# A change to a kernel

A Trainium2 kernel in Tile. Each change is traced through the code before it is run; then its result is given, and at the end why.

## The inputs

From the reference program:

~~~python
D_MODEL = 2048
BATCH = 1
SEQ = 256
DEPTH = 1
DEC_BATCH = 8
DEC_SEQ = 8
PAST_LEN = 2048
PAGE_SIZE = 128
W_A = D_MODEL // 2
HEAD_A = 64
H_A = W_A // HEAD_A
LORA_W = 64
LORA_A = 64
W_B = D_MODEL // 2
DK_B = 128
H_B = W_B // DK_B
DV_B = W_B // H_B
SHIFT_W = 3 * W_A + LORA_W + LORA_A
OFF_ZA = SHIFT_W
OFF_QB = OFF_ZA + W_A
OFF_FB = OFF_QB + W_B
OFF_IB = OFF_FB + W_B
OFF_ZB = OFF_IB + W_B
OFF_GA = OFF_ZB + W_B
OFF_GB = OFF_GA + D_MODEL
P_TOTAL = OFF_GB + D_MODEL
GLA_CHUNK = 16
NORM_EPS = 1e-6
GN_EPS = 64e-5
MAX_INPUT_GATE = 1.0 - 1e-6
kernel_name = "rwkv7_hgrn2_gated_hybrid_step"
_drawn_inputs = setup_inputs
def setup_inputs(seed: int = 0) -> dict:
    key = jax.random.key(seed)
    ks = jax.random.split(key, 24)
    f32 = jnp.float32
    def nrm(k, shape, s):
        return jax.random.normal(k, shape, f32) * s
    return {
        "x_prompt": nrm(ks[0], (BATCH, SEQ, D_MODEL), 1.0),
        "x_sample": nrm(ks[1], (DEC_BATCH, DEC_SEQ, D_MODEL), 1.0),
        "state_rwkv": nrm(ks[2], (DEPTH, DEC_BATCH, H_A, HEAD_A, HEAD_A), 0.3),
        "state_hgrn": nrm(ks[3], (DEPTH, DEC_BATCH, H_B, DK_B, DV_B), 0.3),
        "state_shift": nrm(ks[4], (DEPTH, DEC_BATCH, SHIFT_W), 1.0),
        "norm_g": 1.0 + nrm(ks[5], (DEPTH, D_MODEL), 0.05),
        "w_in": nrm(ks[6], (DEPTH, D_MODEL, P_TOTAL), D_MODEL ** -0.5),
        "shift_mu": jax.random.uniform(ks[7], (DEPTH, SHIFT_W), f32),
        "rwkv_w0": -0.5 + nrm(ks[8], (DEPTH, W_A), 0.5),
        "rwkv_w2": nrm(ks[9], (DEPTH, LORA_W, W_A), 0.5 * LORA_W ** -0.5),
        "rwkv_a0": nrm(ks[10], (DEPTH, W_A), 0.1),
        "rwkv_a2": nrm(ks[11], (DEPTH, LORA_A, W_A), 0.5 * LORA_A ** -0.5),
        "rwkv_k_k": 0.85 + nrm(ks[12], (DEPTH, W_A), 0.05),
        "rwkv_k_a": 1.0 + nrm(ks[13], (DEPTH, W_A), 0.05),
        "rwkv_r_k": nrm(ks[14], (DEPTH, H_A, HEAD_A), 0.1),
        "rwkv_ln_w": 1.0 + nrm(ks[15], (DEPTH, W_A), 0.05),
        "rwkv_ln_b": nrm(ks[16], (DEPTH, W_A), 0.01),
        "hgrn_lb_logits": nrm(ks[17], (DEPTH, W_B), 0.1),
        "hgrn_norm_g": 1.0 + nrm(ks[18], (DEPTH, DV_B), 0.05),
        "proj_a": nrm(ks[19], (DEPTH, W_A, D_MODEL), W_A ** -0.5),
        "proj_b": nrm(ks[20], (DEPTH, W_B, D_MODEL), W_B ** -0.5),
        "w_out": nrm(ks[21], (DEPTH, D_MODEL, D_MODEL), D_MODEL ** -0.5),
        "final_norm_g": 1.0 + nrm(ks[22], (D_MODEL,), 0.05),
    }
def setup_inputs(seed=0):
    import zlib
    import numpy as np
    out = dict(_drawn_inputs(seed))
    spreads = {}
    factors = {'state_hgrn': 5.254,
     'rwkv_k_k': 22.469,
     'rwkv_ln_w': 3.862,
     'rwkv_ln_b': 36.145,
     'hgrn_norm_g': 4.028}
    for name, (base, spread) in spreads.items():
        noise = np.random.default_rng([zlib.crc32(name.encode()), seed]).standard_normal(out[name].shape)
        drawn = base * np.exp(spread * noise) if base else spread * noise
        out[name] = __import__('jax').numpy.asarray(drawn.astype(out[name].dtype))
    for name, factor in factors.items():
        out[name] = (out[name] * factor).astype(out[name].dtype)
    return out
~~~

## The kernel

This version passes the check below. Parts that the changes do not touch are left out, as marked.

~~~python
import math
from contextlib import ExitStack
import concourse.bass as bass
import concourse.tile as tile
from concourse import mybir
from concourse.masks import make_identity
from concourse._compat import with_exitstack
F32 = mybir.dt.float32
F32R = mybir.dt.float32r
U8 = mybir.dt.uint8
AF = mybir.ActivationFunctionType
ALU = mybir.AluOpType
PSUM = bass.MemoryType.PSUM
D = 2048
NP_ = 256
NS = 64
NT = NP_ + NS
NSEQ = 8
LS = 8
KT = D // 128
W_A = 1024
W_B = 1024
SHIFT_W = 3200
OFF_WD = 3072
OFF_ZA = 3200
OFF_QB = OFF_ZA + W_A
OFF_FB = OFF_QB + W_B
OFF_IB = OFF_FB + W_B
OFF_ZB = OFF_IB + W_B
OFF_GA = OFF_ZB + W_B
OFF_GB = OFF_GA + D
NORM_EPS = 1e-6
GN_EPS = 64e-5
MAX_GATE = 1.0 - 1e-6
C0 = math.exp(-0.5)
EXP_LN_SET = 6
NFILL = 4
BUFS = {"r": 1, "k": 1, "v": 1, "za": 2, "q": 2, "f": 2, "i": 1, "zb": 1}
class Op:
    __slots__ = ("eng", "fn", "args", "kw", "cost", "lat", "uses", "mode", "passes", "cols", "stream",
                 "succ", "npred", "ready", "rank", "block", "margin", "wait", "port", "hold", "dma", "n", "group")
def span_of(ap):
    dims = [tuple(x) for x in ap.ap]
    step, n = dims[0]
    p0, off = divmod(ap.offset, step)
    cols = {off}
    for st, cnt in dims[1:]:
        if st:
            cols = {c + st * j for c in cols for j in range(cnt)}
    m = 0
    for c in cols:
        m |= 1 << c
    return ap.tensor.name, p0, p0 + n, m
class Recorder:
    APART, MARGIN, WAIT, OVER = 10, 250, 6000, 130
    LAT = {"PE": 215, "V": 45, "S": 45, "G": 80, "Y": 0}
    def __init__(self, engines, is_big):
        self.real, self.ops, self.spans, self.is_big = engines, [], {}, is_big
        self.block, self.wait, self.group = None, 0, None
    def proxy(self, eng):
        rec, real = self, self.real[eng]
        class Proxy:
            def __getattr__(self, name):
                return lambda *a, **k: rec.add(eng, name, getattr(real, name), a, k)
        return Proxy()
    def add(self, eng, name, fn, args, kw):
        o = Op()
        o.eng, o.fn, o.args, o.kw, o.n = eng, fn, args, kw, len(self.ops)
        aps = [x for x in (*args, *kw.values()) if hasattr(x, "start_partition")]
        out = aps[0]
        free = 1
        for d in out.shape[1:]:
            free *= d
        o.uses = []
        for j, x in enumerate(aps):
            t_ = x.tensor
            if "DRam" in type(t_).__name__:
                continue
            key = (t_.name, x.offset, tuple(map(tuple, x.ap)))
            if key not in self.spans:
                self.spans[key] = span_of(x)
            o.uses.append((*self.spans[key], j == 0, bass.MemoryType.PSUM in str(x.space)))
        o.lat = self.LAT[eng]
        o.dma = "dma" in name
        o.mode = None
        o.block, o.group = self.block, self.group
        o.margin, o.wait = 0, self.wait
        two = sum(bass.MemoryType.PSUM not in str(x.space) for x in aps[1:] if tuple(x.shape[1:]) != (1,)) > 1
        o.hold = two and eng in "VG"
        o.port = two and eng == "V" or eng == "G" and "dma" not in name
        if eng == "PE":
            lhs, rhs = aps[1], aps[2]
# ... lines 93 to 110 left out
        elif eng == "V":
# ... lines 112 to 117 left out
            if name == "tensor_tensor_scan":
                o.cost = 2 * free / 0.96 + 157
        elif eng == "S":
            o.cost = (150 if name == "copy" else 200) + free / 1.2
            if name == "copy" and not o.uses[1][5]:
                o.cost += 40
            if any(tuple(x.shape[1:]) == (1,) and free > 1 for x in aps[1:]):
                o.cost += 60
        elif eng == "G":
            o.cost = 950 if "dma" in name else 95 + free * 0.88 if name == "memset" else 200 + free * 1.66
            if "dma" in name:
                o.lat = 4500
        else:
            o.cost, o.lat = 380, 5500
        self.ops.append(o)
        return o
    def link(self):
        writers, readers, preds = {}, {}, {}
        for o in self.ops:
            o.succ, pred = [], {}
            preds[o.n] = pred
            for name, p0, p1, m, wr, psum in o.uses:
                w = writers.setdefault(name, [])
                r = readers.setdefault(name, [])
                if psum:
                    hit = lambda u: u[1] > p0 and u[0] < p1 or u[3].eng == "PE" == o.eng
                else:
                    hit = lambda u: u[1] > p0 and u[0] < p1 and u[2] & m
                for u in w:
                    if hit(u):
                        pred[u[3].n] = u[3], not u[3].eng == "PE" == o.eng
                if wr or psum:
                    for u in r:
                        if hit(u):
                            pred.setdefault(u[3].n, (u[3], psum and u[3].eng != "PE" or u[3].dma))
            for name, p0, p1, m, wr, psum in o.uses:
                if wr:
                    for book in (writers, readers):
                        book[name] = [u for u in book.get(name, []) if not (u[0] >= p0 and u[1] <= p1
                                                                          and not u[2] & ~m)]
                    writers[name].append((p0, p1, m, o))
                else:
                    readers[name].append((p0, p1, m, o))
            pred.pop(o.n, None)
        groups = {}
        for o in self.ops:
            if o.group is not None:
                groups.setdefault(o.group, []).append(o)
        for members in groups.values():
            own = {o.n for o in members}
            shared = {}
            for o in members:
                for n, (q, data) in preds[o.n].items():
                    if n not in own:
                        shared[n] = q, data or shared.get(n, (q, False))[1]
            for o in members:
                preds[o.n].update(shared)
        for o in self.ops:
            o.npred = len(preds[o.n])
            for q, data in preds[o.n].values():
                q.succ.append((o, data))
        for o in reversed(self.ops):
            o.rank = o.cost + max((q.rank + (o.lat if data else 0) for q, data in o.succ), default=0)
        for members in groups.values():
            top = max(o.rank for o in members)
            for o in members:
                o.rank = top
    def order(self):
# ... lines 186 to 196 left out
        at = {}
# ... lines 198 to 200 left out
        def choose(e):
# ... lines 202 to 211 left out
            if e == "PE":
# ... lines 213 to 218 left out
                elif own:
                    pool = own
                elif part and (run_ >= self.APART and any(t_ - o.ready >= o.wait for o in part) or len(part) == len(can)):
                    pool = part
                else:
# ... lines 224 to 229 left out
            def worth(o):
                if o.block is None:
                    return (3 if e == "Y" else 1), o.rank
                slack = (at[o.block] - gone) * 147 + max(0, free["PE"] - t_)
                return (2 if slack < 4500 else 0), -o.n
# ... lines 235 to 263 left out
def hybrid_step(ctx, tc, x_prompt, x_sample, state_rwkv, state_hgrn, state_shift, norm_g, w_in,
# ... lines 265 to 268 left out
    V, S, G, T = nc.vector, nc.scalar, nc.gpsimd, nc.tensor
    S.add_instruction(mybir.InstLoadActFuncSet(
        name=nc.get_next_instruction_name(), act_func_set_id=EXP_LN_SET, ins=[], outs=[]))
    const = ctx.enter_context(tc.tile_pool(name="const", bufs=1))
    hpool = ctx.enter_context(tc.tile_pool(name="hpool", bufs=1))
    ypool = ctx.enter_context(tc.tile_pool(name="ypool", bufs=1))
    wpool = ctx.enter_context(tc.tile_pool(name="wpool", bufs=1))
    psm = ctx.enter_context(tc.tile_pool(name="psm", bufs=2, space=PSUM))
    rec = ExitStack()
    rconst = rec.enter_context(tc.tile_pool(name="rconst", bufs=1))
    def ctile(shape, name, dt=F32, pool=rconst):
        return pool.tile(shape, dt, name=name, tag=name)
    ident = ctile([128, 128], "ident", pool=const)
# ... lines 282 to 293 left out
    hhi = hpool.tile([128, KT, NT], F32R, name="hhi", tag="hi")
    hlo = hpool.tile([128, KT, NT], F32R, name="hlo", tag="lo")
    HS = [slice(0, 64), slice(64, 128)]
    MU, W0, A0, KK_, KA, RK, LW, LB, LG, HG, NG = 0, 25, 33, 41, 49, 57, 65, 73, 81, 89, 90
    def load(w, c0, k8):
        raw = wpool.tile([128, 8, 128], F32, name="raw", tag="raw", bufs=3)
        nc.sync.dma_start(raw, w[1024 * k8:1024 * k8 + 1024, c0:c0 + 128].rearrange("(k p) c -> p k c", p=128))
        return raw
    def weights(raw, n=1, sub=V):
        hi = wpool.tile([128, 8, 128], F32R, name="whi", tag="whi", bufs=3)
        lo = wpool.tile([128, 8, 128], F32R, name="wlo", tag="wlo", bufs=3)
        for j in range(n):
            ks = slice(8 * j // n, 8 * (j + 1) // n)
            S.copy(hi[:, ks], raw[:, ks])
            sub.tensor_sub(lo[:, ks], raw[:, ks], hi[:, ks].bitcast(F32))
        return hi, lo
    def project(dst, w, c0, nk, xhi, xlo, pre=()):
        for k8 in range(nk // 8):
            hi, lo = pre[k8] if k8 < len(pre) else weights(load(w, c0, k8))
            for q in range(8):
                k = 8 * k8 + q
                T.matmul(dst, hi[:, q, :], xhi[:, k, :], start=(k == 0), stop=False)
                T.matmul(dst, hi[:, q, :], xlo[:, k, :], start=False, stop=False)
                T.matmul(dst, lo[:, q, :], xhi[:, k, :], start=False, stop=(k == nk - 1))
                yield
    def run(gen):
        for _ in gen:
            pass
    win = w_in[0]
    def main(c0, post, pre=()):
        ps = psm.tile([128, 512], F32, name="mps", tag="m")
        yield from project(ps[:, :NT], win, c0, KT, hhi, hlo, pre)
        post(ps[:, :NT])
    with tc.tile_pool(name="start", bufs=1) as st, \
            tc.tile_pool(name="pst", bufs=6, space=PSUM) as pst:
        gq = st.tile([4, 512], F32, name="gq")
        nc.sync.dma_start(gq, norm_g.rearrange("o (r c) -> (o r) c", c=512))
        gb = st.tile([128, D], F32, name="gb")
        xts = []
        for j in range(3):
            xts.append((st.tile([128, D], F32, name=f"xt{j}"), 128 if j < 2 else 64))
# ... lines 335 to 339 left out
        wraw, whi, wlo = ([wpool.tile([128, 8, 128], dt, name=n, tag=n, bufs=3) for _ in range(3)]
                          for n, dt in (("raw", F32), ("whi", F32R), ("wlo", F32R)))
        def fetch(b_, c0, k8):
            nc.sync.dma_start(wraw[b_], win[1024 * k8:1024 * k8 + 1024, c0:c0 + 128]
                              .rearrange("(k p) c -> p k c", p=128))
        def divide(b_, n, sub):
            for j in range(n):
                ks = slice(8 * j // n, 8 * (j + 1) // n)
                S.copy(whi[b_][:, ks], wraw[b_][:, ks])
                sub.tensor_sub(wlo[b_][:, ks], wraw[b_][:, ks], whi[b_][:, ks].bitcast(F32))
            return whi[b_], wlo[b_]
        for k8 in range(2):
            fetch(k8, 128 * 24, k8)
        gr = st.tile([64, 512], F32R, name="gr")
        sel = st.tile([64, 4, 128], F32R, name="sel")
# ... lines 355 to 360 left out
        rows = st.tile([128, 128], F32, name="rows")
        G.memset(rows, 0.0)
        def row_dma(r0, n, src):
            nc.sync.dma_start(rows[r0:r0 + n, :], src)
        row_dma(MU, 25, shift_mu.rearrange("o (r c) -> (o r) c", c=128))
        for r0, t_ in ((W0, w0), (A0, a0), (KK_, k_k), (KA, k_a), (LW, ln_w), (LB, ln_b), (LG, lb_logits)):
# ... lines 367 to 369 left out
        ssr = st.tile([100, 2, 128], F32, name="ssr")
        nc.sync.dma_start(ssr, state_shift[0].rearrange("s (r c) -> (s r) c", c=128)
                          .rearrange("(j q) c -> q j c", j=2))
        fetch(2, 0, 0)
        id64 = ctile([128, 64], "id64")
        G.tensor_add(id64, ident[:, 0:64], ident[:, 64:128])
        def keep_ge(ap, pattern, base, cm, fill=0.0):
            G.affine_select(out=ap, in_=ap, pattern=pattern, compare_op=ALU.is_ge, fill=fill,
                            base=base, channel_multiplier=cm)
        id32 = ctile([128, 32], "id32")
        G.tensor_add(id32, id64[:, 0:32], id64[:, 32:64])
        low_ = HS[0]
        lvs = st.tile([128, 5, 32], F32, name="lvs")
        lvz = ctile([128, 5, 2, 32], "lvz")
        seqm = ctile([128, NSEQ], "seqm")
        mk_lv = {}
        V.memset(lvs[low_], 1.0)
        G.memset(seqm[low_], 1.0)
        for n, sz in enumerate((2, 4, 8, 16, 32)):
            mk_lv[sz] = lvz[:, n]
            lv = lvs[low_, n].rearrange("p (b s) -> p b s", s=sz)
            nb = 32 // sz
            keep_ge(lv, [[-2 * sz, nb], [0, sz]], 0, 1)
            keep_ge(lv, [[2 * sz, nb], [0, sz]], sz - 1, -1)
        keep_ge(seqm[low_], [[-8, 8]], 0, 1)
        keep_ge(seqm[low_], [[8, 8]], 7, -1)
        seq4 = ctile([128, 4], "seq4")
        V.memset(lvz[low_, :, 1], 0.0)
        V.memset(lvz[HS[1], :, 0], 0.0)
        G.tensor_copy(seqm[HS[1]], seqm[low_])
        mk = ctile([128, 3, 2, 64], "mk")
        V.memset(mk[:, 0:2], 1.0)
        for c_ in range(2):
# ... lines 403 to 408 left out
        mf = st.tile([32, 3, 32], F32, name="mf")
        mu8 = ctile([128, 3, 32], "mu8", U8)
        G.memset(mf, 1.0)
        for n, sz in enumerate((8, 8, 16)):
# ... lines 413 to 423 left out
        junk = st.tile([128, D], F32, name="junk")
        ssq = [st.tile([128, 2], F32, name=f"ssq{j}") for j in range(3)]
        def squares(j, hf=None):
            xt, n = xts[j]
            cs = slice(0, D) if hf is None else slice(1024 * hf, 1024 * hf + 1024)
            S.activation(junk[:n, cs], xt[:n, cs], AF.Square, accum_out=ssq[j][:n, hf or 0:(hf or 0) + 1])
        def scale(j):
            n = xts[j][1]
            t_ = ssq[j][:n, 0:1]
            S.activation(t_, t_, AF.Ln, scale=1.0 / D, bias=eps_n[:n])
            S.activation(t_, t_, AF.Exp, scale=-0.5)
        def gain(j, k4, w=1):
            xt, n = xts[j]
            cs = slice(512 * k4, 512 * (k4 + w))
            V.scalar_tensor_tensor(xt[:n, cs], xt[:n, cs], ssq[j][:n, 0:1], gb[:n, cs], op0=ALU.mult, op1=ALU.mult)
        def span(j, k4):
            w = 4 if j < 2 else 8
            return range(w * k4, w * k4 + w), slice(w * k4, w * k4 + w), slice(128 * j, 128 * j + xts[j][1])
        def turn(j, k4):
            xt, n = xts[j]
            ps = pst.tile([128, 512], F32, name="tps", tag="t")
            tps[j, k4] = ps.rearrange("p (k t) -> p k t", t=n)
            for q, k in enumerate(span(j, k4)[0]):
                T.transpose(tps[j, k4][:, q], xt[:n, 128 * k:128 * k + 128], ident[:n, :n])
        def high(j, k4):
            _, ks, tok = span(j, k4)
            S.copy(hhi[:, ks, tok], tps[j, k4])
        def low(j, k4):
            _, ks, tok = span(j, k4)
            V.tensor_sub(hlo[:, ks, tok], tps[j, k4], hhi[:, ks, tok].bitcast(F32))
        wps = psm.tile([128, 512], F32, name="wps", tag="m")
        def warm(n):
            for _ in range(n):
                T.matmul(wps[:, :256], ones[:, :128], ones, start=True, stop=True)
        tps = {}
        with tc.manual_schedule(engines={mybir.EngineType.PE, mybir.EngineType.Activation, mybir.EngineType.DVE,
                                        mybir.EngineType.Pool}):
            ones = st.tile([128, 256], F32R, name="ones")
# ... lines 462 to 472 left out
            for c_ in range(4):
                ps = pst.tile([128, 512], F32, name="gps", tag="t")
                T.matmul(ps, sel[:, c_], gr, start=True, stop=True)
                (V.tensor_copy if c_ % 2 else S.copy)(gb[:, 512 * c_:512 * c_ + 512], ps)
            yz = ctile([128, 2, 2, 2, 64], "yz")
            yd = ctile([128, 2, 2, 64], "yd")
# ... lines 479 to 518 left out
            first_ps = psm.tile([128, 512], F32, name="mps", tag="m")
            def first(part, k4):
                w, x = ((whi, hhi), (whi, hlo), (wlo, hhi))[part]
                for k_ in range(4 * k4, 4 * k4 + 4):
                    T.matmul(first_ps[:, :NT], w[k4 // 2][:, k_ % 8], x[:, k_], start=part == 0 and k_ == 0,
                             stop=part == 2 and k_ == KT - 1)
            def half(b_, hf):
                ks = slice(4 * hf, 4 * hf + 4)
                S.copy(whi[b_][:, ks], wraw[b_][:, ks])
                G.tensor_sub(wlo[b_][:, ks], wraw[b_][:, ks], whi[b_][:, ks].bitcast(F32))
# ... lines 529 to 564 left out
            ps = pst.tile([128, 512], F32, name="cps", tag="t")
            T.transpose(ps[:, :128], rows, ident)
            V.tensor_copy(cols, ps[:, :106])
            ps = pst.tile([128, 512], F32, name="sps", tag="t")
# ... lines 569 to 583 left out
    def bounds():
        V.tensor_scalar(neg, cols[:, W0:W0 + 16], -1.0, 0.0, op0=ALU.mult, op1=ALU.add)
        V.tensor_sub(lbt[:, 0, :], cols[:, LG:LG + 8], cols[:, LG:LG + 8])
        S.activation(lbt[:, 1, :], lbt[:, 0, :], AF.Exp)
        V.reciprocal(lbt[:, 2, :], lbt[:, 1, :])
        V.tensor_mul(lbt[:, 1, :], lbt[:, 1, :], lbt[:, 2, :])
        V.tensor_sub(lbt[:, 0, :], lbt[:, 1, :], lbt[:, 1, :])
        V.tensor_scalar(omlb, lbt[:, 0, :], -1.0, 1.0, op0=ALU.mult, op1=ALU.add)
    def sigm(out, in_, bias=0.0, sign=1.0):
        S.activation(out, in_, AF.Exp, scale=-sign, bias=bias)
        S.activation(out, out, AF.Ln, bias=1.0)
        S.activation(out, out, AF.Exp, scale=-1.0)
    ya = ypool.tile([128, 8, NT], F32, name="ya", tag="ya")
    yb = ypool.tile([128, 8, NT], F32, name="yb", tag="yb")
    sga = ypool.tile([128, max(NFILL, 1), NT], F32, name="sga", tag="sga")
    pa = rec.enter_context(tc.tile_pool(name="pa", bufs=1))
    pb = rec.enter_context(tc.tile_pool(name="pb", bufs=1))
    psa = rec.enter_context(tc.tile_pool(name="psa", bufs=1, space=PSUM))
    psb = rec.enter_context(tc.tile_pool(name="psb", bufs=1, space=PSUM))
    psy = rec.enter_context(tc.tile_pool(name="psy", bufs=1, space=PSUM))
    rings = {}
    def ring(pool, tag, shape, bufs, dt, size, clear=False):
        if (pool.name, tag) not in rings:
            n_ = size or math.prod(shape[1:])
            rings[pool.name, tag] = [0, [pool.tile([128, n_], dt, name=f"{tag}_{j}", tag=f"{tag}_{j}")
                                         for j in range(bufs)]]
            for t_ in rings[pool.name, tag][1]:
                if clear:
                    G.memset(t_ if dt == F32 else t_.bitcast(F32), 0.0)
        r_ = rings[pool.name, tag]
        t_ = r_[1][r_[0] % len(r_[1])]
        r_[0] += 1
        t_ = t_[:shape[0], :math.prod(shape[1:])]
        if len(shape) == 2:
            return t_
        names = "abcdef"[:len(shape) - 1]
        return t_.rearrange(f"p ({' '.join(names)}) -> p {' '.join(names)}", **dict(zip(names, shape[1:])))
    SIZES = {"uK": 384, "uS": 384, "uE": 384, "uA": 320, "uB": 384, "uQ": 320, "big": 512, "s0t": 512, "v": 384,
             "w1": 384, "w2": 320, "w3": 320, "ks": 128, "ket": 256, "o": NT}
    CLEAR = {"uB", "uE", "ys", "rhs", "rhs2", "k3", "vm", "w1", "vt", "att", "attc", "az", "rz"}
    def at(name, shape=(128, NT), tag=None, bufs=1, dt=F32):
        tag = tag or name
        return ring(pa, tag, list(shape), bufs, dt, SIZES.get(tag), tag in CLEAR)
    def bt(name, shape=(128, NT), tag=None, bufs=1, dt=F32):
        tag = tag or name
        return ring(pb, tag, list(shape), bufs, dt, SIZES.get(tag), tag in CLEAR)
    def aps(name="aps"):
        return ring(psa, "a", [128, 512], 3, F32, None)
    def bps(name="bps"):
        return ring(psb, "b", [128, 512], 2, F32, None)
    def parts(src, tile_=at):
        hi, lo = tile_("rh", tag="rh" if tile_ is at else "vm", dt=F32R), tile_("rl", dt=F32R)
        S.copy(hi, src)
        V.tensor_sub(lo, src, hi.bitcast(F32))
        return hi, lo
    def sums(ps, mat, hi_lo):
        for j, x in enumerate(hi_lo):
            T.matmul(ps, mat, x, start=j == 0, stop=j == 1)
    def shifted(idx, dst, ps):
        p = at("pad", (128, 329))
        sm = p[:, 257:329].rearrange("p (s i) -> p s i", i=9)
# ... lines 645 to 656 left out
    def d_tail(d):
        return d[:, 256:328].rearrange("p (s i) -> p s i", i=9)[:, :, 1:9]
    def rwkv(p, r, k, vp, za):
# ... lines 660 to 672 left out
        V.tensor_scalar(kk, k, c(KK_), 0.0, op0=ALU.mult, op1=ALU.add)
# ... lines 674 to 690 left out
        S.activation(q, q, AF.Exp, scale=-0.5)
        V.tensor_mul(kk, kk, q)
        B = at("B", tag="uB")
        V.tensor_tensor_scan(B, rs_a, s, 0.0, op0=ALU.mult, op1=ALU.add)
# ... lines 695 to 706 left out
        S.activation(e2, B, AF.Exp, scale=C0)
# ... lines 708 to 732 left out
        V.tensor_scalar(a, a, 1.0, c(KA), op0=ALU.subtract, op1=ALU.mult)
        V.scalar_tensor_tensor(a, a, 1.0, k, op0=ALU.add, op1=ALU.mult)
# ... lines 735 to 737 left out
        ps = aps("ps0")
# ... lines 739 to 743 left out
        V.scalar_tensor_tensor(bon, r, c(RK), a, op0=ALU.mult, op1=ALU.mult)
        bks = at("bks", (128, 2, 2, 32))
        for a_ in range(2):
            V.tensor_mul(bks[:, a_].rearrange("p j (s i) -> p j s i", i=8),
                         bk2[:, 4, :, 32 * a_:32 * a_ + 32].rearrange("p j (s i) -> p j s i", i=8),
                         f[:, None, 8 + 4 * a_:12 + 4 * a_, None].to_broadcast([128, 2, 4, 8]))
        az = at("az", (128, 2, 2, 96))
        rz = at("rz", (128, 4, 2, 2, 8))
        for h in range(2):
            for s_ in range(2):
                own = arp[HS[h], 4, :, h]
                G.tensor_copy(az[HS[s_], h].rearrange("p a (e f) -> p a e f", f=48)[:, :, :, 8 * s_:8 * s_ + 8],
                              own[:, 0].rearrange("p (a e b i) -> p a e b i", a=2, e=2, b=2)[:, :, :, s_])
                G.tensor_copy(rz[HS[s_], :, h, s_], own[:, 1].rearrange("p (a b i) -> p a b i", b=2, i=8)[:, :, s_])
        g2 = at("g2", (128, 5, 2, 2, 64))
        M = at("M", (128, 3, 2, 64), tag="uE")
        banks = [aps("pg") for _ in HS]
        own = [ring(psy, "y", [128, 512], 1, F32, None), aps("pg")]
        side_by_side([((banks[h][:, 128 * ci:128 * ci + 128] if ci < 4 else own[h][:, :128],
                        bk2[HS[h], ci].rearrange("p j t -> p (j t)"), arp[HS[h], ci, :, h]),
                       dict(start=True, stop=True)) for ci in range(5) for h in range(2)])
        for h in range(2):
            V.tensor_mul(g2[:, 0:4, :, h].rearrange("p (a c) x t -> p a (c x) t", c=2),
                         banks[h].rearrange("p (a c t) -> p a c t", a=2, t=64),
                         mk[:, 0:2].rearrange("p c x t -> p (c x) t")[:, None].to_broadcast([128, 2, 4, 64]))
        for h in range(2):
            V.tensor_mul(g2[:, 4, :, h], own[h][:, :128].rearrange("p (x t) -> p x t", x=2), mk[:, 2])
        nd = at("nd", (128, 2, 2, 64), tag="big")
        for c_ in range(2):
            S.copy(nd[HS[c_]], g2[HS[c_], c_:4:2, 0])
        ps = aps("pM")
        for cp in range(2):
            T.transpose(ps[:, 128 * cp:128 * cp + 128], nd[:, cp].rearrange("p h t -> p (h t)"), ident)
        T.transpose(ps[:, 256:384], g2[:, 4, 0].rearrange("p h t -> p (h t)"), ident)
        xt = at("xt", (128, 6, 64), tag="uB")
        S.copy(xt[:, 0:5].rearrange("p c t -> p (c t)"), ps[:, :320])
        for h in range(2):
            for c_ in range(2):
                S.copy(M[HS[c_], 0:2, h], xt[HS[h], c_:4:2])
            S.copy(M[0:64, 2, h], xt[HS[h], 4])
        two = lambda t_, x: t_.rearrange("p a (b two) -> p a b two", two=2)[:, :, :, x]
        two4 = lambda t_, x: t_.rearrange("p a h (b two) -> p a h b two", two=2)[:, :, :, :, x]
        ys = at("ys", (128, 2, 64))
        idx = [two(id64[:, None], j).to_broadcast([128, 5, 32]) for j in range(2)]
        V.tensor_mul(two(xt[:, 0:5], 0), two(xt[:, 0:5], 0), idx[1])
        V.tensor_sub(two(xt[:, 0:5], 0), idx[0], two(xt[:, 0:5], 0))
        G.tensor_copy(two(xt[:, 0:5], 1), idx[1])
        for c_ in range(2):
            y = yz[HS[c_], :, c_]
            src = two4(g2[HS[c_], c_:4:2, 0], 1)
            ix = [two(id64[HS[c_], None], j)[:, None].to_broadcast([64, 2, 2, 32]) for j in range(2)]
            G.tensor_mul(two4(y, 1), src, ix[0])
            G.tensor_sub(two4(y, 1), ix[1], two4(y, 1))
            G.tensor_copy(two4(y, 0), ix[0])
            G.tensor_copy(yd[HS[c_]], y)
        ix = [two(id64[0:64, None], j).to_broadcast([64, 2, 32]) for j in range(2)]
        G.tensor_mul(two(ys[0:64], 1), two(g2[0:64, 4, 0], 1), ix[0])
        G.tensor_sub(two(ys[0:64], 1), ix[1], two(ys[0:64], 1))
        G.tensor_copy(two(ys[0:64], 0), ix[0])
        bk = at("bk", (128, 5, 128))
        ps = aps("pbt")
        for ci in range(4):
            T.transpose(ps[:, 128 * ci:128 * ci + 128], bk2[:, ci].rearrange("p j t -> p (j t)"), ident)
        S.copy(bk[:, 0:4].rearrange("p c k -> p (c k)"), ps)
        ps = aps("pbs")
        T.transpose(ps[:, :128], bks.rearrange("p a j t -> p (a j t)"), ident)
        S.copy(bk[:, 4], ps[:, :128])
        for sz in (2, 4, 8, 16, 32):
            smp = sz < 8
            if sz > 2:
                xt = at("xt", (128, 6, 64), tag="uB")
                px = aps("pX")
                for cp in range(2):
                    T.transpose(px[:, 128 * cp:128 * cp + 128], yd[:, cp].rearrange("p h t -> p (h t)"), ident)
                if smp:
                    T.transpose(px[:, 256:384], ys.rearrange("p h t -> p (h t)"), ident)
                n = 5 if smp else 4
                S.copy(xt[:, 0:n].rearrange("p c t -> p (c t)"), px[:, :64 * n])
            ahead = lambda t_: t_.rearrange("p (x two s) -> p x two s", two=2, s=sz)[:, :, 1, :]
            n = 5 if smp else 4
            ps = aps("pP")
            for cp in range(2):
                T.matmul(ps[:, 128 * cp:128 * cp + 128], M[:, cp].rearrange("p h t -> p (h t)"),
                         ahead(yz[:, cp].rearrange("p c h t -> p (c h t)")), start=True, stop=True)
            if smp:
                T.matmul(ps[:, 256:320], M[:, 2].rearrange("p h t -> p (h t)"), ahead(ys.rearrange("p h t -> p (h t)")),
                         start=True, stop=True)
            pp = at("pp", (128, 5, 64))
            V.tensor_mul(pp[:, :n], ps[:, :64 * n].rearrange("p (c x) -> p c x", x=64),
                         mk_lv[sz].rearrange("p h t -> p (h t)")[:, None].to_broadcast([128, n, 64]))
            ps = aps("pD")
            for cp in range(2):
                T.matmul(ps[:, 128 * cp:128 * cp + 128], xt[:, 2 * cp:2 * cp + 2, :].rearrange("p c t -> p (c t)"),
                         pp[:, 2 * cp:2 * cp + 2].rearrange("p c x -> p (c x)"), start=True, stop=True)
            if smp:
                T.matmul(ps[:, 256:320], xt[:, 4:6, :].rearrange("p c t -> p (c t)"), pp[:, 4], start=True, stop=True)
            for c_ in range(2):
                d = ps[HS[c_], :256].rearrange("p (a c x s) -> p a c x s", a=2, c=2, s=sz)[:, :, c_]
                y = yz[HS[c_], :, c_].rearrange("p a h (b two s) -> p a (h b) two s", two=2, s=sz)[:, :, :, 1, :]
                V.tensor_sub(y, y, d)
                if sz < 32:
                    S.copy(yd[HS[c_]].rearrange("p a h (b two s) -> p a (h b) two s", two=2, s=sz)[:, :, :, 1, :], y)
            if smp:
                yv = ys[0:64].rearrange("p h (b two s) -> p (h b) two s", two=2, s=sz)[:, :, 1, :]
                V.tensor_sub(yv, yv, ps[0:64, 256:320].rearrange("p (x s) -> p x s", s=sz))
        bp = parts(bon)
        pbn = aps("pbn")
        sums(pbn[:, :NT], jr_sum, bp)
# ... lines 852 to 958 left out
        py = ring(psy, "y", [128, 512], 1, F32, None)
# ... lines 960 to 978 left out
        ps = aps("pyc")
# ... lines 980 to 988 left out
        ps = aps("pvar")
        sums(ps[:, :NT], jr_mean, sp)
        S.activation(sq, ps[:, :NT], AF.Ln, bias=eps_g)
        S.activation(sq, sq, AF.Exp, scale=-0.5)
        V.tensor_mul(yc, yc, sq)
        V.tensor_scalar(yc, yc, c(LW), c(LB), op0=ALU.mult, op1=ALU.add)
        V.tensor_add(yc, yc, bon)
        V.tensor_mul(ya[:, p, :], yc, sg)
    def together(*gens):
        gens = list(gens)
        while gens:
            gens = [g for g in gens if next(g, gens) is not gens]
            if gens:
                yield
    def hgrn(hd, q, k, v, zb):
# ... lines 1004 to 1011 left out
        S.activation(lg, k, AF.Ln, scale=-1.0, bias=1.0)
        vt = bt("vt", (128, 3, 128))
        ps = bps("pvt")
# ... lines 1015 to 1025 left out
        F = bt("F")
        V.tensor_tensor_scan(F, rs_b, lg, 0.0, op0=ALU.mult, op1=ALU.add)
        F8 = F.rearrange("p (b i) -> p b i", i=8)
        R = bt("R")
# ... lines 1030 to 1038 left out
        att = bt("att", (128, 2 * 128 + 64))
# ... lines 1040 to 1067 left out
        ps = bps("pos")
# ... lines 1069 to 1085 left out
        attc = bt("attc", (128, 2, 32))
# ... lines 1087 to 1101 left out
        ps = bps("pke")
        T.transpose(ps[:, :128], es.rearrange("p x t -> p (x t)"), ident)
        k3 = bt("k3", (128, 2, 128), dt=F32R)
# ... lines 1105 to 1109 left out
        ps = bps("pot")
# ... lines 1111 to 1129 left out
        for x, e, t_, tk_ in ((kq128[:, 0], R, k, slice(0, 128)), (kq128[:, 1], F, q, slice(128, 256)),
                              (ke, R, k, slice(128, 256))):
# ... lines 1132 to 1136 left out
        ps = bps("pke2")
# ... lines 1138 to 1140 left out
        ps = bps("pse")
# ... lines 1142 to 1148 left out
        ps = bps("po")
# ... lines 1150 to 1159 left out
        ps = bps("pms")
        sums(ps[:, :NT], jr_all, sp)
        S.activation(sq, ps[:, :NT], AF.Ln, bias=eps_n)
        S.activation(sq, sq, AF.Exp, scale=-0.5)
        V.scalar_tensor_tensor(o, o, cols[:, HG:HG + 1], sq, op0=ALU.mult, op1=ALU.mult)
        V.tensor_mul(yb[:, hd, :], o, sz_)
    def shift_state():
        for g, (s_, n) in enumerate(((0, 5), (5, 4))):
            ps = bps("psh")
            T.transpose(ps[:25 * n, :128], shc[:, s_:s_ + n].rearrange("p s r -> p (s r)"), ident)
            sh = bt("sh", (125, 128), tag="ks")
            S.copy(sh[:25 * n], ps[:25 * n, :128])
            if g == 0:
                Y.dma_start(p_shift[0, 0].rearrange("(r c) -> r c", c=128), sh[:25])
            k = 1 - g
            Y.dma_start(s_shift[0, 4 * g:4 * g + 4].rearrange("s (r c) -> (s r) c", c=128), sh[25 * k:25 * k + 100])
    def side_by_side(products):
        book.group = len(book.ops)
        for args, kw in products:
            T.matmul(*args, **kw)
        book.group = None
    def wd_ad(ps):
        lsh = at("lsh", tag="uQ")
        shifted(24, lsh, ps)
        lo, hi = HS
        S.activation(lsh[lo], lsh[lo], AF.Exp, scale=2.0)
        S.activation(lsh[lo], lsh[lo], AF.Ln, bias=1.0)
        S.activation(lsh[lo], lsh[lo], AF.Exp, scale=-1.0)
        V.tensor_scalar(lsh[lo], lsh[lo], -2.0, 1.0, op0=ALU.mult, op1=ALU.add)
        for dst, low, own, other in ((lora_w, lora_lw, lo, hi), (lora_a, lora_la, hi, lo)):
            S.copy(dst[own], lsh[own])
            V.tensor_sub(low[own], lsh[own], dst[own].bitcast(F32))
            S.copy(dst[other], lsh[own])
    def record_all():
        io = {}
        ra = {"n": 0}
        mps = [psm.tile([128, 512], F32, name="mps", tag="m"), first_ps]
# ... lines 1197 to 1217 left out
        for p in range(8):
            for key, idx in (("r", p), ("k", 8 + p), ("v", 16 + p)):
                def post(ps, key=key, idx=idx):
                    t_ = at(key, (128, 384) if key == "v" else (128, NT), bufs=BUFS[key])
                    io[key] = t_
                    if key == "v":
                        G.memset(t_[:, 0:64], 0.0)
                        t_ = t_[:, 64:]
                    shifted(idx, t_, ps)
# ... lines 1227 to 1229 left out
                def post(ps, pool=pool, key=key):
                    io[key] = pool(key, (128, NT), bufs=BUFS[key])
                    S.copy(io[key], ps)
# ... lines 1233 to 1240 left out
    with tc.manual_schedule():
# ... lines 1242 to 1244 left out
        V, S, G, T, Y = (book.proxy(e) for e in ("V", "S", "G", "PE", "Y"))
        record_all()
        V, S, G, T = real
# ... lines 1248 to 1250 left out
    fin = ctx.enter_context(tc.tile_pool(name="fin", bufs=1))
    mhi = fin.tile([128, KT, NP_], F32R, name="mhi")
    mlo = fin.tile([128, KT, NP_], F32R, name="mlo")
    ms = fin.tile([128, KT, 2, NS], F32R, name="ms")
    pso = [ctx.enter_context(tc.tile_pool(name="pso0", bufs=1, space=PSUM))]
    prj = ExitStack()
    fpr = prj.enter_context(tc.tile_pool(name="fpr", bufs=1))
    psf = prj.enter_context(tc.tile_pool(name="psf", bufs=2, space=PSUM))
    def split(y, name, pool, tag):
        hi = pool.tile([128, 8, NT], F32R, name=name + "h", tag=tag)
        lo = fpr.tile([128, 8, NT], F32R, name=name + "l")
        for g in range(4):
            gs = slice(2 * g, 2 * g + 2)
            S.copy(hi[:, gs], y[:, gs])
            V.tensor_sub(lo[:, gs], y[:, gs], hi[:, gs].bitcast(F32))
        return hi, lo
    yah, yal = split(ya, "ya", fpr, "yah")
    ybh, ybl = split(yb, "yb", ypool, "ya")
    for m in range(KT):
        if m < NFILL:
            ga = sga[:, m, :]
        else:
            ga = fpr.tile([128, NT], F32, name="ga", tag="ga", bufs=2)
            run(main(OFF_GA + 128 * m, lambda ps: sigm(ga, ps)))
        gbt = fpr.tile([128, NT], F32, name="gbt", tag="gbt", bufs=2)
        run(main(OFF_GB + 128 * m, lambda ps: sigm(gbt, ps)))
        ps = psf.tile([128, 512], F32, name="ppa", tag="f")
        run(project(ps[:, :NT], proj_a[0], 128 * m, 8, yah, yal))
        mt = fpr.tile([128, NT], F32, name="mt", tag="mt", bufs=2)
        V.tensor_mul(mt, ga, ps[:, :NT])
        ps = psf.tile([128, 512], F32, name="ppb", tag="f")
# ... lines 1282 to 1289 left out
    xa = hpool.tile([128, 2, D], F32, name="xa", tag="hi")
    xb = hpool.tile([128, 2, D], F32, name="xb", tag="lo")
# ... lines 1292 to 1294 left out
    last = ctx.enter_context(tc.tile_pool(name="last", bufs=1))
    pso.append(ctx.enter_context(tc.tile_pool(name="pso1", bufs=1, space=PSUM)))
    ssq = last.tile([128, 3, 5], F32, name="ssq")
    rs = [last.tile([128, 1], F32, name=f"rs{j}") for j in range(3)]
    def fetch_columns(n, kk, pool, tag, bufs):
        raw = pool.tile([128, 2, 512], F32, name="raw", tag="raw" + tag, bufs=bufs)
        nc.sync.dma_start(raw, w_out[0, 256 * kk:256 * kk + 256, 512 * n:512 * n + 512]
                          .rearrange("(k p) c -> p k c", p=128))
        return raw
    def divide_columns(raw, pool, tag):
        hi = pool.tile([128, 2, 512], F32R, name="whi", tag="whi" + tag, bufs=1 if tag else 3)
        lo = pool.tile([128, 2, 512], F32R, name="wlo", tag="wlo" + tag, bufs=1 if tag else 3)
        S.copy(hi, raw)
        V.tensor_sub(lo, raw, hi.bitcast(F32))
        return hi, lo
    def columns(n, kk):
        return divide_columns(fetch_columns(n, kk, wpool, "", 3), wpool, "")
    def rows(pt, j, k, hi, lo):
        pt = pt[:, :hi.shape[-1]]
        first, end = k == 0, k == KT - 1
        if j < 2:
            h, l = (t_[:, k, 128 * j:128 * j + 128] for t_ in (mhi, mlo))
            T.matmul(pt, h, hi, start=first, stop=False)
            T.matmul(pt, l, hi, start=False, stop=False)
            T.matmul(pt, h, lo, start=False, stop=end)
        else:
            h = ms[:, k].rearrange("p x t -> p (x t)")
            T.matmul(pt, h, hi, start=first, stop=False)
            T.matmul(pt, h, lo, start=False, stop=end)
    def place(j, c0, w=512):
        return (slice(0, 128), slice(c0, c0 + w)) if j < 2 else (HS[c0 // 1024], slice(c0 % 1024, c0 % 1024 + w))
    def add(pt, j, n, c0, w=512):
        own, cs = place(j, c0, w)
        y = yx[j][own, cs]
        if j < 2:
            V.tensor_add(y, y, pt[:, :w])
        else:
            for sl in HS:
                V.tensor_add(y, y, pt[sl, :w])
        jk = last.tile([128, 512], F32, name="jk", tag="jk")
        S.activation(jk[own, :w], y, AF.Square, scale=D ** -0.5, accum_out=ssq[own, j, n:n + 1])
    out_tiles = lambda n: [pso[n % 2].tile([128, 512], F32, name=f"po{j}", tag=f"o{j}") for j in range(3)]
# ... lines 1337 to 1364 left out
    with tc.manual_schedule(engines={mybir.EngineType.PE, mybir.EngineType.Activation, mybir.EngineType.DVE}):
        tail.append(columns(3, 7))
        pts = out_tiles(3)
        for j in range(3):
# ... lines 1369 to 1371 left out
            for n, pt in enumerate((pts[j],) if j < 2 else (pts[j], pso[0].tile([128, 512], F32, name="po0", tag="o0"))):
# ... lines 1373 to 1398 left out
            else:
                rr = last.tile([128, 1], F32, name="rr")
# ... lines 1401 to 1410 left out
_INS = ['x_prompt', 'x_sample', 'state_rwkv', 'state_hgrn', 'state_shift', 'norm_g', 'w_in',
# ... lines 1412 to 1414 left out
_OUTS = [(1, 256, 2048), (8, 8, 2048), (1, 1, 16, 64, 64), (1, 1, 8, 128, 128), (1, 1, 3200),
         (1, 8, 16, 64, 64), (1, 8, 8, 128, 128), (1, 8, 3200)]
def kernel(**inputs):
# ... lines 1418 to 1422 left out
    for name in _INS:
        a = _np.ascontiguousarray(inputs[name])
        arrays[f"in_{name}_dram"] = a
        args.append(nc.dram_tensor(f"in_{name}_dram", a.shape, mybir.dt.from_np(a.dtype), kind="ExternalInput").ap())
    for i, shape in enumerate(_OUTS):
        args.append(nc.dram_tensor(f"out_{i}_dram", shape, F32, kind="ExternalOutput").ap())
# ... lines 1429 to 1433 left out
~~~

## The check

Each version is built for the chip and then run in the instruction-level simulator with its race detector on. The run must end, and the outputs must be finite and agree with the reference within bounds. A version can fail by a data race, a semaphore race, a deadlock, NaN or inf, wrong values, a read of memory that it has not written, or a refusal by the build. The simulator fills memory that was never written with NaN and refuses most reads of bytes that still belong to an earlier tile. Tile gives a tile its slot at its first write; tiles of one tag take their slots in the order in which the code first writes them, while other ready work may be reordered; a deadlock over slots is found when the kernel is built. The race detector takes semaphore waits and drains, with what follows from them, as order. Queue order serves between TensorE's matmuls and transposes, except in the row-tile case below; on another engine it does not order a compute instruction's write after an earlier compute instruction's read, whatever the distance. It also counts as data races, when nothing orders them, two engines on one PSUM bank and 32-partition quadrant, reads included; two matmuls from different row tiles of one tiling mode into one bank and quadrant; and two Pool instructions in which different Q7 cores both read or both write the same 16 partitions, the cores being counted from each operand's start partition. A wait on an engine's compute instruction covers its earlier compute instructions. Most reads of SBUF or PSUM bytes last written under another tensor's name are refused, padding included.

## Change 1, to the kernel above

~~~diff
--- before.py
+++ after.py
@@ -75,6 +75,8 @@
         for j, x in enumerate(aps):
             t_ = x.tensor
             if "DRam" in type(t_).__name__:
+                if t_.name.startswith("scr"):
+                    o.uses.append((t_.name, 0, 1, 1, j == 0, False))
                 continue
             key = (t_.name, x.offset, tuple(map(tuple, x.ap)))
             if key not in self.spans:
@@ -128,7 +130,7 @@
             if "dma" in name:
                 o.lat = 4500
         else:
-            o.cost, o.lat = 380, 5500
+            o.cost, o.lat = 380, 2600 if any(u[0].startswith("scr") for u in o.uses) else 5500
         self.ops.append(o)
         return o
     def link(self):
@@ -371,21 +373,24 @@
         nc.sync.dma_start(ssr, state_shift[0].rearrange("s (r c) -> (s r) c", c=128)
                           .rearrange("(j q) c -> q j c", j=2))
         fetch(2, 0, 0)
-        id64 = ctile([128, 64], "id64")
+        id64 = st.tile([128, 64], F32, name="id64")
         G.tensor_add(id64, ident[:, 0:64], ident[:, 64:128])
         def keep_ge(ap, pattern, base, cm, fill=0.0):
             G.affine_select(out=ap, in_=ap, pattern=pattern, compare_op=ALU.is_ge, fill=fill,
                             base=base, channel_multiplier=cm)
+        id8 = ctile([128, 64], "id8")
+        G.memset(id8, 0.0)
+        G.memset(id8[:, 0:64:9], 1.0)
         id32 = ctile([128, 32], "id32")
         G.tensor_add(id32, id64[:, 0:32], id64[:, 32:64])
         low_ = HS[0]
-        lvs = st.tile([128, 5, 32], F32, name="lvs")
-        lvz = ctile([128, 5, 2, 32], "lvz")
+        lvs = st.tile([128, 3, 32], F32, name="lvs")
+        lvz = ctile([128, 3, 2, 32], "lvz")
         seqm = ctile([128, NSEQ], "seqm")
         mk_lv = {}
         V.memset(lvs[low_], 1.0)
         G.memset(seqm[low_], 1.0)
-        for n, sz in enumerate((2, 4, 8, 16, 32)):
+        for n, sz in enumerate((8, 16, 32)):
             mk_lv[sz] = lvz[:, n]
             lv = lvs[low_, n].rearrange("p (b s) -> p b s", s=sz)
             nb = 32 // sz
@@ -620,7 +625,7 @@
         return t_.rearrange(f"p ({' '.join(names)}) -> p {' '.join(names)}", **dict(zip(names, shape[1:])))
     SIZES = {"uK": 384, "uS": 384, "uE": 384, "uA": 320, "uB": 384, "uQ": 320, "big": 512, "s0t": 512, "v": 384,
              "w1": 384, "w2": 320, "w3": 320, "ks": 128, "ket": 256, "o": NT}
-    CLEAR = {"uB", "uE", "ys", "rhs", "rhs2", "k3", "vm", "w1", "vt", "att", "attc", "az", "rz"}
+    CLEAR = {"uB", "uE", "ys", "dn", "rhs", "rhs2", "k3", "vm", "w1", "vt", "att", "attc", "az", "rz"}
     def at(name, shape=(128, NT), tag=None, bufs=1, dt=F32):
         tag = tag or name
         return ring(pa, tag, list(shape), bufs, dt, SIZES.get(tag), tag in CLEAR)
@@ -756,7 +761,7 @@
                               own[:, 0].rearrange("p (a e b i) -> p a e b i", a=2, e=2, b=2)[:, :, :, s_])
                 G.tensor_copy(rz[HS[s_], :, h, s_], own[:, 1].rearrange("p (a b i) -> p a b i", b=2, i=8)[:, :, s_])
         g2 = at("g2", (128, 5, 2, 2, 64))
-        M = at("M", (128, 3, 2, 64), tag="uE")
+        M = at("M", (128, 2, 2, 64), tag="uE")
         banks = [aps("pg") for _ in HS]
         own = [ring(psy, "y", [128, 512], 1, F32, None), aps("pg")]
         side_by_side([((banks[h][:, 128 * ci:128 * ci + 128] if ci < 4 else own[h][:, :128],
@@ -774,32 +779,47 @@
         ps = aps("pM")
         for cp in range(2):
             T.transpose(ps[:, 128 * cp:128 * cp + 128], nd[:, cp].rearrange("p h t -> p (h t)"), ident)
-        T.transpose(ps[:, 256:384], g2[:, 4, 0].rearrange("p h t -> p (h t)"), ident)
-        xt = at("xt", (128, 6, 64), tag="uB")
-        S.copy(xt[:, 0:5].rearrange("p c t -> p (c t)"), ps[:, :320])
         for h in range(2):
             for c_ in range(2):
-                S.copy(M[HS[c_], 0:2, h], xt[HS[h], c_:4:2])
-            S.copy(M[0:64, 2, h], xt[HS[h], 4])
-        two = lambda t_, x: t_.rearrange("p a (b two) -> p a b two", two=2)[:, :, :, x]
-        two4 = lambda t_, x: t_.rearrange("p a h (b two) -> p a h b two", two=2)[:, :, :, :, x]
+                S.copy(M[HS[c_], :, h], ps[HS[h], :256].rearrange("p (a c s) -> p a c s", c=2, s=64)[:, :, c_])
+        lows = at("lows", (128, 4, 8, 8), tag="pp")
+        each = lambda n: seqm[:, None, :, None].to_broadcast([128, n, 8, 8])
+        G.tensor_mul(lows, nd.rearrange("p a h (b j) -> p (a h) b j", j=8), each(4))
+        dn = at("dn", (128, 6, 8))
+        V.tensor_reduce(dn[:, 0:4], lows.rearrange("p c b j -> p c j b"), axis=mybir.AxisListType.X, op=ALU.add)
+        V.tensor_reduce(dn[0:64, 4:6], g2[0:64, 4, 0].rearrange("p h (b j) -> p h j b", j=8),
+                        axis=mybir.AxisListType.X, op=ALU.add)
+        there = lambda t_: t_.rearrange("(c p) j -> p c j", c=6)
+        whole = lambda t_: t_.rearrange("(q i) j -> q (i j)", i=8)
+        Y.dma_start(there(scratch[0]), dn)
+        nb = at("nb", (96, 64), tag="pp")
+        Y.dma_start(nb, whole(scratch[0]))
+        y8 = at("y8", (96, 64))
+        V.tensor_sub(y8, id8[:96], nb)
+        t8 = nb
+        four = lambda o_, *d: bass.AP(y8.tensor, y8.offset + o_, [y8.ap[0], *d])
+        t4 = t8[:, 0:4].rearrange("p (a i) -> p a i", i=2)
+        V.tensor_mul(t4, four(2, [36, 2], [8, 2]), four(19, [36, 2], [0, 2]))
+        V.tensor_add(four(3, [36, 2], [8, 2]), four(3, [36, 2], [8, 2]), t4)
+        V.tensor_mul(t4, four(10, [36, 2], [1, 2]), four(1, [36, 2], [0, 2]))
+        V.tensor_add(four(2, [36, 2], [1, 2]), four(2, [36, 2], [1, 2]), t4)
+        t64 = t8.rearrange("p (i j k) -> p i j k", j=4, k=4)
+        p16 = at("p16", (96, 4, 4))
+        V.tensor_mul(t64, four(4, [8, 4], [0, 4], [1, 4]), four(36, [0, 4], [1, 4], [8, 4]))
+        V.tensor_reduce(p16, t64, axis=mybir.AxisListType.X, op=ALU.add)
+        V.tensor_mul(t64, four(0, [8, 4], [0, 4], [1, 4]),
+                     p16.rearrange("p k j -> p j k")[:, None].to_broadcast([96, 4, 4, 4]))
+        V.tensor_reduce(four(4, [8, 4], [1, 4]), t64, axis=mybir.AxisListType.X, op=ALU.add)
+        Y.dma_start(whole(scratch[1]), y8)
+        ye = at("ye", (128, 6, 8))
+        Y.dma_start(ye, there(scratch[1]))
         ys = at("ys", (128, 2, 64))
-        idx = [two(id64[:, None], j).to_broadcast([128, 5, 32]) for j in range(2)]
-        V.tensor_mul(two(xt[:, 0:5], 0), two(xt[:, 0:5], 0), idx[1])
-        V.tensor_sub(two(xt[:, 0:5], 0), idx[0], two(xt[:, 0:5], 0))
-        G.tensor_copy(two(xt[:, 0:5], 1), idx[1])
+        wide = lambda t_: t_.rearrange("p h (b j) -> p h b j", j=8)
+        spread = lambda x, n: ye[x, 4 * (n == 2):4 * (n == 2) + n, None, :].to_broadcast([x.stop - x.start, n, 8, 8])
+        G.tensor_mul(yd.rearrange("p a h (b j) -> p (a h) b j", j=8), spread(slice(0, 128), 4), each(4))
+        G.tensor_mul(wide(ys[0:64]), spread(slice(0, 64), 2), each(2)[0:64])
         for c_ in range(2):
-            y = yz[HS[c_], :, c_]
-            src = two4(g2[HS[c_], c_:4:2, 0], 1)
-            ix = [two(id64[HS[c_], None], j)[:, None].to_broadcast([64, 2, 2, 32]) for j in range(2)]
-            G.tensor_mul(two4(y, 1), src, ix[0])
-            G.tensor_sub(two4(y, 1), ix[1], two4(y, 1))
-            G.tensor_copy(two4(y, 0), ix[0])
-            G.tensor_copy(yd[HS[c_]], y)
-        ix = [two(id64[0:64, None], j).to_broadcast([64, 2, 32]) for j in range(2)]
-        G.tensor_mul(two(ys[0:64], 1), two(g2[0:64, 4, 0], 1), ix[0])
-        G.tensor_sub(two(ys[0:64], 1), ix[1], two(ys[0:64], 1))
-        G.tensor_copy(two(ys[0:64], 0), ix[0])
+            S.copy(yz[HS[c_], :, c_], yd[HS[c_]])
         bk = at("bk", (128, 5, 128))
         ps = aps("pbt")
         for ci in range(4):
@@ -808,44 +828,30 @@
         ps = aps("pbs")
         T.transpose(ps[:, :128], bks.rearrange("p a j t -> p (a j t)"), ident)
         S.copy(bk[:, 4], ps[:, :128])
-        for sz in (2, 4, 8, 16, 32):
-            smp = sz < 8
-            if sz > 2:
-                xt = at("xt", (128, 6, 64), tag="uB")
-                px = aps("pX")
-                for cp in range(2):
-                    T.transpose(px[:, 128 * cp:128 * cp + 128], yd[:, cp].rearrange("p h t -> p (h t)"), ident)
-                if smp:
-                    T.transpose(px[:, 256:384], ys.rearrange("p h t -> p (h t)"), ident)
-                n = 5 if smp else 4
-                S.copy(xt[:, 0:n].rearrange("p c t -> p (c t)"), px[:, :64 * n])
+        for sz in (8, 16, 32):
+            xt = at("xt", (128, 4, 64), tag="uB")
+            px = aps("pX")
+            for cp in range(2):
+                T.transpose(px[:, 128 * cp:128 * cp + 128], yd[:, cp].rearrange("p h t -> p (h t)"), ident)
+            S.copy(xt.rearrange("p c t -> p (c t)"), px[:, :256])
             ahead = lambda t_: t_.rearrange("p (x two s) -> p x two s", two=2, s=sz)[:, :, 1, :]
-            n = 5 if smp else 4
             ps = aps("pP")
             for cp in range(2):
                 T.matmul(ps[:, 128 * cp:128 * cp + 128], M[:, cp].rearrange("p h t -> p (h t)"),
                          ahead(yz[:, cp].rearrange("p c h t -> p (c h t)")), start=True, stop=True)
-            if smp:
-                T.matmul(ps[:, 256:320], M[:, 2].rearrange("p h t -> p (h t)"), ahead(ys.rearrange("p h t -> p (h t)")),
-                         start=True, stop=True)
-            pp = at("pp", (128, 5, 64))
-            V.tensor_mul(pp[:, :n], ps[:, :64 * n].rearrange("p (c x) -> p c x", x=64),
-                         mk_lv[sz].rearrange("p h t -> p (h t)")[:, None].to_broadcast([128, n, 64]))
+            pp = at("pp", (128, 4, 64))
+            V.tensor_mul(pp, ps[:, :256].rearrange("p (c x) -> p c x", x=64),
+                         mk_lv[sz].rearrange("p h t -> p (h t)")[:, None].to_broadcast([128, 4, 64]))
             ps = aps("pD")
             for cp in range(2):
                 T.matmul(ps[:, 128 * cp:128 * cp + 128], xt[:, 2 * cp:2 * cp + 2, :].rearrange("p c t -> p (c t)"),
                          pp[:, 2 * cp:2 * cp + 2].rearrange("p c x -> p (c x)"), start=True, stop=True)
-            if smp:
-                T.matmul(ps[:, 256:320], xt[:, 4:6, :].rearrange("p c t -> p (c t)"), pp[:, 4], start=True, stop=True)
             for c_ in range(2):
                 d = ps[HS[c_], :256].rearrange("p (a c x s) -> p a c x s", a=2, c=2, s=sz)[:, :, c_]
                 y = yz[HS[c_], :, c_].rearrange("p a h (b two s) -> p a (h b) two s", two=2, s=sz)[:, :, :, 1, :]
                 V.tensor_sub(y, y, d)
                 if sz < 32:
                     S.copy(yd[HS[c_]].rearrange("p a h (b two s) -> p a (h b) two s", two=2, s=sz)[:, :, :, 1, :], y)
-            if smp:
-                yv = ys[0:64].rearrange("p h (b two s) -> p (h b) two s", two=2, s=sz)[:, :, 1, :]
-                V.tensor_sub(yv, yv, ps[0:64, 256:320].rearrange("p (x s) -> p x s", s=sz))
         bp = parts(bon)
         pbn = aps("pbn")
         sums(pbn[:, :NT], jr_sum, bp)
@@ -1163,6 +1169,8 @@
         S.activation(sq, sq, AF.Exp, scale=-0.5)
         V.scalar_tensor_tensor(o, o, cols[:, HG:HG + 1], sq, op0=ALU.mult, op1=ALU.mult)
         V.tensor_mul(yb[:, hd, :], o, sz_)
+    scr = ctx.enter_context(tc.tile_pool(name="scr", bufs=1, space=bass.MemoryType.DRAM))
+    scratch = [scr.tile([768, 8], F32, name=f"scr{j}", tag=f"scr{j}") for j in range(2)]
     def shift_state():
         for g, (s_, n) in enumerate(((0, 5), (5, 4))):
             ps = bps("psh")
~~~

### Trace

1. Hunks in order.
 - `add`: DRAM operands whose name starts with `scr` enter `o.uses` as `(name, 0, 1, 1, wr, False)`. A `Y` DMA on them gets latency 2600.
 - Start: `id64` moves from `rconst` to `st`. `id8` [128,64] is new in `rconst`. `lvs`/`lvz` keep three levels (8, 16, 32).
 - `CLEAR` gains `dn`.
 - `rwkv`: `M` has two planes and is copied straight from PSUM `pM`. The sz 1→2 start and levels 2 and 4 give way to an 8x8 inversion through DRAM `scratch`, with tiles `lows`, `nb` (tag `pp`), `dn`, `y8`, `p16`, `ye`. Level loop is 8, 16, 32 without the sample branch.
 - A DRAM pool `scr` with two [768, 8] tiles.

2. Recorder edges for the scratch. Round p records write scr0, read scr0, write scr1, read scr1. All four carry span 0..1 with mask 1, so `hit` is true for each pair on one name. The read of scr0 gets the write as a predecessor. The next round's write finds the reader through `if wr or psum`. If a DRAM tile's handle type lacked "DRam", `span_of` would run instead: `there` gives step 8, columns 1024c+j; `whole` gives step 64, columns 0..63. Bits 0..7 overlap, so the edge exists there too. The completion waits come from the framework, which tracks accesses of a DRAM-pool tile. The Trainium skill's DMA page says two DMAs on one queue are not ordered and that the full completion increment is what orders them; a tracked read-after-write gives exactly that wait.

3. Layout through DRAM. `there`: row c*128+p, column j. `whole`: q = row//8, i = row%8, so `nb[q, 8i+j] = dn[8(q%16)+i, q//16, j]`. First q=0: partitions 0..7, c=0. Middle q=40: c=2, partitions 64..71. Last q=95: c=5, partitions 120..127. 768*8 = 96*64 = 6144 elements on both sides. The return trip is the inverse.

4. Is every byte of `dn` written? `dn[:, 0:4]` covers all partitions and `dn[0:64, 4:6]` half of them. `dn[64:128, 4:6]` comes from the ring's `G.memset`, because "dn" is in `CLEAR`, and one buffer keeps it zero in later rounds. Rows q=88..95 thus become the identity, finite and unused.

5. Diagonal extraction. `lows` is `nd[p,(a h),8b+j] * seqm[p,b]`; `seqm` is 1 for 8b <= p%64 <= 8b+7, both halves. The sum over b leaves the block's own 8 columns. For the sample, `g2[0:64,4,0]` is summed without `seqm`, so it must already be block diagonal. The sample product is multiplied by `mk[:, 2]`, whose construction is in left-out lines; independent sequences require that masking for the neighbouring products of the same multiply. Likewise the old levels never read the diagonal or lower triangle of `nd`, and the new code does. `mk` is applied to all of it, and a state read before the token's update needs strict masking. Strictness is not visible; it remains a small open point.

6. Does the arithmetic invert I+U? `y8 = id8 - nb`; `id8[:, 0:64:9]` sets 0, 9, ..., 63. First pair: offsets 2, 10 (n02, n12) times 19 (n23) are added to 3, 11; the +36 trip does the block at row 4. Then 10, 11 (n12, n13') times 1 (n01) go to 2, 3. Result n03 + n02·n23 + n01·n13' is the exact upper triangular inverse. For 8x8: `four(4,[8,4],[0,4],[1,4])` is B[i,k], `four(36,[0,4],[1,4],[8,4])` is Dinv[k,j], so `p16` = B·Dinv. Then `four(0, ...)` is Ainv[i,k] against `p16[k,j]`, reduced to offset 4+8i+j. Ainv·(-U)·Dinv is the correct sign. Largest offset 36+3+24 = 63, inside the 64-element row.

7. In-place hazards. `t8 = nb` is overwritten after `tensor_sub` read it; `t64` overlays `t4` after both adds; the last reduce overwrites B, whose product already sits in `p16`. All are tile-tracked accesses and recorded predecessors. The explicit `bass.AP(y8.tensor, ...)` keeps the tensor handle, so `span_of` yields real columns for these views.

8. Ring sizes. "pp" has no entry in `SIZES`; its first request is `lows`, 4*8*8 = 256. `pp` now asks 4*64 = 256 and `nb` 64. Fits. `M` 256 and `xt` 256 fit 384. Bytes in `pa`: +192 +192 +256 +64 -256; `rconst` -512 for `lvz`, `id64` replaced by `id8`. Space falls slightly.

9. `M` from PSUM. `pM` holds [(h t), cp, (c s)]; `ps[HS[h], :256]` viewed (a c s) at c_ equals the old `xt[HS[h], c_:4:2]`. Only 256 columns are written and only those are read. ScalarE may read PSUM; the next PE write of that ring bank is linked to these readers by partition overlap.

10. Rebuild. `yd[p,a,h,8b+j] = ye[p,(a h),j]*seqm[p,b]`, then `yz[HS[c_], :, c_]` is copied from it; the other half of `yz` stays as set earlier, as the later matmul needs. `ys[0:64]` gets both heads. At sz=8 `xt` is the transpose of this `yd`, the same block inverse that the old loop had reached after 2 and 4. Ranges 8, 16, 32 all have `mk_lv` entries.

11. Engine legality. The new Pool products and memsets have only SBUF operands. Every new printed Pool operand starts at partition 0, so its cores match the partitions; a Pool operand that starts elsewhere, such as `az[HS[1]]`, would still need order, whatever its tensor, against those of them with which it shares 16 partitions that different cores both read or both write. VectorE two-input operations start at partition 0, so the quadrants agree. Reductions run in fp32 over the free axis, which VectorE permits. Patterns have at most three free dimensions.

12. Names gone from `rwkv`, among them: `id64`, `two`, `two4`, `idx`. All printed later uses are gone; `id32` is built while `st` is open. `scr` is entered in `ctx` after pools held by `rec`, which close first. It is in DRAM and shares no SBUF or PSUM stack with them, though a global nesting rule cannot be excluded from the printed lines.

13. Weighing. No certain fault appears. The riskiest access is `Y.dma_start(nb, whole(scratch[0]))`, closed by the `scr` entry in `o.uses` plus tile tracking of the DRAM tile. Residual risks are unseen masks, the pool nesting and DRAM tile handling. The forecast is a pass.

Verdict before the run: it passes the check (chance of passing: 75 in 100).

### Result

The version passed the check.

## Why change 1 passed

A near version read memory that it had not written, or went out of bounds:

~~~text
RuntimeError: Attempt to read data for sbuf tensor dn_0_513 (id: 103) accessed memory that's potentially conflicting with
  - junk_188 (line 429, id: 46)
~~~

From that version to this one:

~~~diff
--- before.py
+++ after.py
@@ -626,5 +626,5 @@
     SIZES = {"uK": 384, "uS": 384, "uE": 384, "uA": 320, "uB": 384, "uQ": 320, "big": 512, "s0t": 512, "v": 384,
              "w1": 384, "w2": 320, "w3": 320, "ks": 128, "ket": 256, "o": NT}
-    CLEAR = {"uB", "uE", "ys", "rhs", "rhs2", "k3", "vm", "w1", "vt", "att", "attc", "az", "rz"}
+    CLEAR = {"uB", "uE", "ys", "dn", "rhs", "rhs2", "k3", "vm", "w1", "vt", "att", "attc", "az", "rz"}
     def at(name, shape=(128, NT), tag=None, bufs=1, dt=F32):
         tag = tag or name
@@ -793,9 +793,9 @@
         whole = lambda t_: t_.rearrange("(q i) j -> q (i j)", i=8)
         Y.dma_start(there(scratch[0]), dn)
-        nb = at("nb", (96, 64))
+        nb = at("nb", (96, 64), tag="pp")
         Y.dma_start(nb, whole(scratch[0]))
         y8 = at("y8", (96, 64))
         V.tensor_sub(y8, id8[:96], nb)
-        t8 = at("t8", (96, 64), tag="pp")
+        t8 = nb
         four = lambda o_, *d: bass.AP(y8.tensor, y8.offset + o_, [y8.ap[0], *d])
         t4 = t8[:, 0:4].rearrange("p (a i) -> p a i", i=2)
@@ -812,5 +812,5 @@
         V.tensor_reduce(four(4, [8, 4], [1, 4]), t64, axis=mybir.AxisListType.X, op=ALU.add)
         Y.dma_start(whole(scratch[1]), y8)
-        ye = at("ye", (128, 6, 8), tag="dn")
+        ye = at("ye", (128, 6, 8))
         Y.dma_start(ye, there(scratch[1]))
         ys = at("ys", (128, 2, 64))
~~~

The easiest place to break is `Y.dma_start(there(scratch[0]), dn)`, which reads all 128 partitions and all 6 planes of `dn`. The two reductions do not write all of that: `dn[:, 0:4]` covers every partition, but `dn[0:64, 4:6]` covers only the lower half. The remainder, `dn[64:128, 4:6]`, is written only by the ring's `G.memset(t_ ...)`, which runs when the tag is in `CLEAR`. The change adds `"dn"` there. With no `SIZES` entry the tile has 6*8 = 48 columns, so the memset covers it whole. One buffer keeps those zeros in later rounds, because `ye` has its own tag.

The near version lacks `"dn"` in `CLEAR`. Its message, a read of `dn_0_513` conflicting with `junk_188`, names exactly this: bytes last written as the start phase's `junk`, read under the name `dn`. The message does not name the reading instruction; likely it is the DMA into `scratch[0]`. The deciding rule is the check's: most reads of bytes last written under another tensor's name are refused, and this was one.

The `scr` entries in `o.uses` keep the recorder from issuing the scratch round trip out of order, while the completion waits come from the tracking of the DRAM tiles. The return trip, written through `whole` and read through `there`, inverts the outward one.

On a chip. No chip run of this version is shown, and a pass in the simulator leaves that open.

The trace in hindsight. Step 4 decided it, naming the unwritten part of `dn` and the `CLEAR` entry that fills it. Its detail is incomplete: "Rows q=88..95 thus become the identity" omits plane 4, so the rows are q=72..79 and q=88..95. Step 5 is false in "the old levels never read the diagonal or lower triangle of `nd`": the old code transposed `nd` whole into `pM` and copied it into `M`; the masks and the zeros in `yz` dropped the values. The strictness of `mk` in step 5, the contents of `yz` in step 10 and the closing of `rec` in step 12 rested on left-out lines. The pass settles in the simulator that values, pool nesting and the scratch tiles' tracking are acceptable.

To carry over. When a tile that is only partly computed is sent whole by a DMA, list the region no instruction writes and find what fills it under that tile's own name before the first read, here the `CLEAR` entry.
